# A change to a kernel

A Trainium2 kernel in Tile for eight cores. Each change is traced through the code before it is run; then its result is given, and at the end why.

## The inputs

From the reference program:

~~~python
D_MODEL = 1024
BATCH = 1
SEQ = 1024
DEPTH = 1
DEC_BATCH = 1
DEC_SEQ = 2048
PAST_LEN = 128
FOURIER_GROUPS = 4
FOURIER_GROUP_DIM = 128
FOURIER_WIDTH = FOURIER_GROUPS * FOURIER_GROUP_DIM
N_HEADS = 8
N_KV_HEADS = 2
HEAD_DIM = 64
ATTN_WIDTH = N_HEADS * HEAD_DIM
KV_WIDTH = N_KV_HEADS * HEAD_DIM
WINDOW = 128
BLOCK = 128
N_BUCKETS = 32
MAX_DISTANCE = 128
MIX_WIDTH = FOURIER_WIDTH + ATTN_WIDTH
IN_WIDTH = FOURIER_WIDTH + ATTN_WIDTH + 2 * KV_WIDTH
N_EXPERTS = 16
CAPACITY_FACTOR = 2
D_EXPERT = 1024
EPS = 1e-6
kernel_name = "hybrid_fnet_swa_ec_encoder"
_drawn_inputs = setup_float32
def setup_float32(seed: int = 0) -> dict:
    key = jax.random.key(0)
    ks = jax.random.split(key, 16)
    f32 = jnp.float32
    nrm = lambda k, shape, scale: jax.random.normal(k, shape, f32) * scale
    return {
        "x_prompt": nrm(ks[0], (BATCH, SEQ, D_MODEL), 1.0),
        "x_sample": nrm(ks[1], (DEC_BATCH, DEC_SEQ, D_MODEL), 1.0),
        "w_in": nrm(ks[2], (DEPTH, D_MODEL, IN_WIDTH), D_MODEL ** -0.5),
        "w_fourier": nrm(ks[3], (DEPTH, FOURIER_GROUPS, FOURIER_GROUP_DIM, FOURIER_GROUP_DIM), FOURIER_GROUP_DIM ** -0.5),
        "attn_sink": nrm(ks[4], (DEPTH, N_HEADS), 0.5),
        "rel_bias": nrm(ks[5], (N_BUCKETS, N_HEADS), 0.1),
        "w_out": nrm(ks[6], (DEPTH, MIX_WIDTH, D_MODEL), MIX_WIDTH ** -0.5),
        "norm_mix": 1.0 + nrm(ks[7], (DEPTH, D_MODEL), 0.02),
        "norm_ffn": 1.0 + nrm(ks[8], (DEPTH, D_MODEL), 0.02),
        "w_router": nrm(ks[9], (DEPTH, D_MODEL, N_EXPERTS), D_MODEL ** -0.5),
        "w_gate": nrm(ks[10], (DEPTH, N_EXPERTS, D_MODEL, D_EXPERT), D_MODEL ** -0.5),
        "w_up": nrm(ks[11], (DEPTH, N_EXPERTS, D_MODEL, D_EXPERT), D_MODEL ** -0.5),
        "w_down": nrm(ks[12], (DEPTH, N_EXPERTS, D_EXPERT, D_MODEL), D_EXPERT ** -0.5),
        "norm_final": 1.0 + nrm(ks[13], (D_MODEL,), 0.02),
    }
def setup_float32(seed=0):
    import zlib
    import numpy as np
    out = dict(_drawn_inputs(seed))
    spreads = {}
    factors = {'attn_sink': 8.0,
     'rel_bias': 5.646,
     'norm_mix': 4.055,
     'norm_ffn': 3.86,
     'norm_final': 2.745}
    for name, (base, spread) in spreads.items():
        noise = np.random.default_rng([zlib.crc32(name.encode()), seed]).standard_normal(out[name].shape)
        drawn = base * np.exp(spread * noise) if base else spread * noise
        out[name] = __import__('jax').numpy.asarray(drawn.astype(out[name].dtype))
    for name, factor in factors.items():
        out[name] = (out[name] * factor).astype(out[name].dtype)
    return out
def setup_inputs():
    return {k: jnp.asarray(v).astype(jnp.bfloat16) for k, v in setup_float32(0).items()}
~~~

## The kernel

This version passes the check below. Parts that the changes do not touch are left out, as marked.

~~~python
import ml_dtypes
import numpy as np
import concourse.bass as bass
import concourse.libnrt as libnrt
from concourse import mybir
from concourse.libnrt import PhysicalAddress
from concourse.kernels.custom_comms.operand import get_peer_info
BF = mybir.dt.bfloat16
F16 = mybir.dt.float16
F32 = mybir.dt.float32
U32 = mybir.dt.uint32
AF = mybir.ActivationFunctionType
ALU = mybir.AluOpType
AX = mybir.AxisListType
EPS = 1e-6
NEG = -1e30
GROUPS = [list(range(8))]
KM = 15
NIT = 6
SLO = -101.0
SHI = 0.5
def input_shard_spec():
    e = (None, ("core_a", "core_b", "hbm"), None, None)
    return {"w_gate": e, "w_up": e, "w_down": e}
def t5_bucket(rel):
    ret = np.where(rel > 0, 16, 0)
    n = np.abs(rel)
    large = 8 + (np.log(np.maximum(n, 1).astype(np.float32) / np.float32(8)) / np.float32(np.log(16.0)) * np.float32(8)).astype(np.int32)
    large = np.minimum(large, 15)
    return ret + np.where(n < 8, n, large)
def make_consts():
    c = {}
# ... lines 33 to 38 left out
    for core in range(8):
# ... lines 40 to 47 left out
    R, q = p // 16, p % 16
# ... lines 49 to 60 left out
    oh = np.zeros((33, 512), np.float32)
    oh[t5_bucket(rel), np.arange(512)] = 1
# ... lines 63 to 69 left out
    c["iota"] = np.tile(np.arange(256), (128, 1)).astype(np.float16)
# ... lines 71 to 89 left out
    for it in range(NIT):
# ... lines 91 to 93 left out
def kernel(tc, ins, outs):
    nc = tc.nc
    C = make_consts()
    K = {n: nc.inline_tensor(a, name="cst_" + n) for n, a in C.items()}
    pid = nc.partition_id()
    xp, xs = ins["x_prompt"][0], ins["x_sample"][0]
    Hd = [nc.dram_tensor("h_p", [1024, 1024], F16), nc.dram_tensor("h_s", [2048, 1024], F16)]
    Pd = [[nc.dram_tensor("p_p", [1024, 1024], BF)],
          [nc.dram_tensor("p_s0", [2048, 512], BF), nc.dram_tensor("p_s1", [2048, 512], BF)]]
    bd = nc.dram_tensor("bias_d", [8, 512], BF)
# ... lines 104 to 107 left out
    pb = ctx.enter_context(tc.sbuf_pool(name="mid", bufs=1))
    wg0 = ctx.enter_context(tc.sbuf_pool(name="wg0", bufs=1))
    psp = ctx.enter_context(tc.psum_pool(name="ps", bufs=8))
    def ps(shape, dt=F32):
        return psp.tile(shape, dt, tag="bank", name="bank")
    alt = [0]
    def evac(out, in_, eng=None):
        alt[0] += 1
        e = eng or ("v" if alt[0] % 2 else "s")
        if e == "v":
            return nc.vector.tensor_copy(out, in_)
        return nc.scalar.copy(out, in_)
    pacm = tc.sbuf_pool(name="ph1", bufs=1)
    pa = pacm.__enter__()
    def cload(pool, name, shape, dt, src=None, eng=None):
        t = pool.tile(shape, dt, name="c_" + name)
        (eng or nc.sync).dma_start(out=t[:], in_=K[name][:, :] if src is None else src)
        return t
    XS = [pa.tile([128, 8, 128], BF, name="XSp"), pa.tile([128, 8, 256], BF, name="XSs")]
    XC = [pa.tile([128, 8, 384], BF, name="XCp"), pa.tile([128, 8, 512], BF, name="XCs")]
    WI = pa.tile([128, 8, 1280], BF, name="WI")
    WG = WI[:].bitcast(F16)
    wi = ins["w_in"][0].rearrange("(k p) n -> p k n", p=128)
    def tload(dst, src):
        nc.sync.dma_start_transpose(out=dst, in_=src)
# ... lines 133 to 136 left out
    RB = pa.tile([33, 8], BF, name="RB")
# ... lines 138 to 140 left out
    gm = pa.tile([128, 8], BF, name="gm")
# ... lines 142 to 146 left out
    WF = pa.tile([128, 4, 128], BF, name="WF")
    nc.scalar.dma_start(out=WF[:], in_=ins["w_fourier"][0].rearrange("g c d -> c g d"))
    TW = pa.tile([128, 3, 3, 128], F16, name="TW")
# ... lines 150 to 152 left out
    sink = cp.tile([128, 8], BF, name="sink")
# ... lines 154 to 159 left out
    WO = pb.tile([128, 8, 1024], BF, name="WO", tag="big")
    nc.sync.dma_start(out=WO[:], in_=ins["w_out"][0].rearrange("(k p) n -> p k n", p=128))
    XR = cp.tile([128, 3, 1024], BF, name="XR")
# ... lines 163 to 165 left out
    GF = cp.tile([128, 1024], BF, name="GF")
    nc.sync.dma_start(out=GF[:], in_=ins["norm_ffn"][:, :].to_broadcast([128, 1024]))
    WR = cp.tile([128, 8, 16], BF, name="WR")
    nc.sync.dma_start(out=WR[:], in_=ins["w_router"][0].rearrange("(k p) e -> p k e", p=128))
    pfx = cload(cp, "pfx", [128, 512], F16, eng=nc.sync)
    steps = cload(cp, "steps", [128, NIT * 2 * KM], F32, eng=nc.sync)
    iota = cload(cp, "iota", [128, 256], F16, eng=nc.sync)
    val = cload(cp, "val", [128, 2 * 24 * 4], F16, eng=nc.sync)
    scan = cload(cp, "scan", [128, 96], F32, eng=nc.sync)
    GL = cp.tile([128, 1024], BF, name="GL")
    nc.sync.dma_start(out=GL[:], in_=ins["norm_final"][:].unsqueeze(0).to_broadcast([128, 1024]))
    W = {}
    chain = []
    def bulk(out, in_):
        i = nc.sync.dma_start(out=out, in_=in_)
        if len(chain) >= 2:
            tc.add_manual_dep(i.ins, chain[-2].ins.name, mybir.DependencyInfo(mybir.DependencyClass.Sync, mybir.DependencyReason.DATA), reason="bulk loads in pairs")
        chain.append(i)
    def wload(pool, n, e):
        t = pool.tile([128, 8, 1024], BF, name=f"{n}{e}")
        src = ins["w_" + n][0, e].rearrange("(k p) n -> p k n", p=128)
        for c in range(0, 8, 2):
            bulk(t[:, c:c + 2, :], src[:, c:c + 2, :])
        W[n, e] = t
    wload(wg0, "gate", 0)
    Z = pa.tile([128, 512], BF, name="Z")
# ... lines 192 to 195 left out
    epst = cp.tile([128, 1], F32, name="epst")
    nc.vector.memset(epst[:], EPS)
    mhalf = cp.tile([128, 1], F32, name="mhalf")
    nc.vector.memset(mhalf[:], -0.5)
    onesb = pa.tile([128, 128], BF, name="onesb")
    nc.vector.memset(onesb[:], 1.0 / 1024)
    gmf = pa.tile([128, 8], F32, name="gmf")
    nc.vector.tensor_copy(gmf[:], gm[:])
    sinkf = cp.tile([128, 8], F32, name="sinkf")
    nc.vector.tensor_scalar(sinkf[:], sink[:], -1.0, None, ALU.mult)
    pt = ps([8, 512])
    nc.tensor.matmul(pt[:], lhsT=RB[:, :], rhs=oneh[:, :], start=True, stop=True)
    bsb = pa.tile([8, 512], BF, name="bsb")
    nc.vector.tensor_copy(bsb[:], pt[:])
    nc.gpsimd.dma_start(out=bd[:, :], in_=bsb[:])
    B1 = pb.tile([128, 8, 384], BF, name="B1", tag="g6", bufs=2)
    src = bd[:, :]
    BQ = pa.tile([128, 8, 384], BF, name="BQ", tag="SQ", bufs=2)
    nc.gpsimd.dma_start(out=BQ[:], in_=bass.AP(tensor=src.tensor, offset=src.offset, ap=[[1, 128], [512, 8], [1, 384]]))
    CW = pa.tile([128, 4, 256], F16, name="CW")
    RBC = {}
    RTC = {}
    def stats(nm, X, n, tok):
        pt = ps([128, n])
        nt = n // 128
        if tok:
            pt2 = ps([128, 2 * nt])
        for kh in range(2):
            SQ = pa.tile([128, 4, n], BF, name="SQ" + nm, tag="SQ", bufs=2)
# ... lines 225 to 232 left out
        r = pa.tile([128, n], F32, name="rb" + nm)
# ... lines 234 to 236 left out
        if tok:
            r = pa.tile([128, nt], F32, name="rt" + nm)
# ... lines 239 to 251 left out
        pt = ps([128, 512])
# ... lines 253 to 255 left out
        pt = ps([128, 384])
        nc.tensor.matmul(pt[:], lhsT=flip[:], rhs=BQ[:, h, :], start=True, stop=True)
        evac(B1[:, h, :], pt[:])
    Y = pb.tile([128, 3, 2, 512], F16, name="Y", tag="g6", bufs=2)
    def fourier(seq):
        n = 128 * (1 + seq)
        zfT = pa.tile([128, 4, n], F16, name=f"zfT{seq}")
# ... lines 263 to 267 left out
        for t in range(seq, 1 + 2 * seq):
            l = t - seq
            UV = pa.tile([128, 2, 4, 128], F16, name="UV", tag="UV", bufs=2)
# ... lines 271 to 287 left out
    def qkv(seq):
        nq, nk = (128, 384) if seq == 0 else (256, 512)
        X, rb, rt = XC[seq], RBC[f"c{seq}"], RTC[f"c{seq}"]
        qT[seq] = pb.tile([128, 4, nq], F16, name=f"qT{seq}", tag="g4", bufs=4)
        KV = pb.tile([128, 3, nk], F16, name=f"KV{seq}", tag="g4", bufs=4)
        kT[seq] = (KV[:, 0, :], KV[:, 2, :])
        V[seq] = KV[:, 1, :].rearrange("p (t d) -> p t d", d=128)
        pt = ps([128, nk])
# ... lines 296 to 310 left out
    A = [pb.tile([128, 1, 8, 64], F16, name="Ap"), pb.tile([128, 2, 8, 64], F16, name="As")]
    def attend(seq):
        heads = [(b, h) for b in range(1 + seq) for h in range(8)]
        st = {}
        blk = {}
        def score(i):
            b, h = heads[i]
            if h == 0:
                nm = cp.tile([128, 8], F32, name="nm", tag="nm", bufs=2)
                den = cp.tile([128, 8], F32, name="den", tag="den", bufs=2)
                blk[b] = (nm, den)
            nm, den = blk[b]
            m, par, s = h // 2, h % 2, h // 4
            rows = slice(64 * par, 64 * par + 64)
            ed = {(0, 0): [(0, 0), (1, 256)], (1, 0): [(2, 0)], (1, 1): [(3, 256)]}[seq, b]
            sp = ps([128, 384])
            nc.tensor.matmul(sp[:], lhsT=qT[seq][rows, m, b * 128:(b + 1) * 128], rhs=kT[seq][s ^ par][rows, b * 128:b * 128 + 384], start=True, stop=False)
            for j, (v, c) in enumerate(ed):
                nc.tensor.matmul(sp[:, c:c + 128], lhsT=ident[:], rhs=edge[:, v, :], start=False, stop=j == len(ed) - 1)
            tt = pb.tile([128, 384], F32, name="tt", tag="tt", bufs=3)
            nc.vector.tensor_tensor_reduce(tt[:], sp[:], B1[:, h, :], -1.0, sinkf[:, h:h + 1], ALU.add, ALU.min, accum_out=nm[:, h:h + 1])
            P = pb.tile([128, 384], F16, name="P", tag="P", bufs=4)
            nc.scalar.activation(P[:], tt[:], AF.Exp, bias=nm[:, h:h + 1], scale=-1.0, accum_out=den[:, h:h + 1])
            st[i] = P
        def trans(i):
            P = st.pop(i)
            tp = ps([128, 3, 128], F16)
            for j in range(3):
                nc.tensor.transpose(tp[:, j, :], P[:, j * 128:(j + 1) * 128], ident[:])
            PT = pb.tile([128, 3, 128], F16, name="PT", tag="PT", bufs=3)
            evac(PT[:], tp[:], "s" if i % 8 in (1, 4, 6) else "v")
            st[i, "t"] = PT
        def apply(i):
            b, h = heads[i]
            s = h // 4
            PT = st.pop((i, "t"))
            if h == 0:
                blk[b, "o"] = ps([128, 8, 64])
            op = blk[b, "o"]
            for j in range(3):
                nc.tensor.matmul(op[:, h, :], lhsT=PT[:, j, :], rhs=V[seq][:, b + j, s * 64:s * 64 + 64], start=j == 0, stop=j == 2)
            if h == 7:
                nm, den = blk[b]
                ex = cp.tile([128, 8], F32, name="ex", tag="ex", bufs=2)
                nc.vector.tensor_tensor(ex[:], nm[:], sinkf[:], ALU.subtract)
                nc.scalar.activation(ex[:], ex[:], AF.Exp)
                nc.vector.tensor_tensor(den[:], den[:], ex[:], ALU.add)
                nc.vector.reciprocal(den[:], den[:])
                nc.vector.tensor_tensor(A[seq][:, b], op[:], den[:].unsqueeze(2).to_broadcast([128, 8, 64]), ALU.mult)
        for i in range(len(heads) + 3):
            if 2 <= i < len(heads) + 2:
                trans(i - 2)
            if i >= 3:
                apply(i - 3)
            if i < len(heads):
                score(i)
            yield
    YR = {}
    AR = {}
    def send(seq):
        if seq == 0:
            YR[0] = pb.tile([128, 1024], F16, name="YRp")
            AR[0] = pb.tile([128, 512], F16, name="ARp")
        else:
            YR[1] = pb.tile([128, 2, 1024], F16, name="YRs", tag="g4", bufs=4)
            AR[1] = pb.tile([128, 1024], F16, name="ARs")
        with tc.collective(replica_groups=GROUPS, shared_outs=[YR[seq][:], AR[seq][:]], sems=2, stream=f"s{seq}") as cc:
            s0, s1 = cc.sems
            i0 = 0
            if seq == 0:
                i0 += cc.remote_dma_broadcast_einops(YR[0][:], Y[:, 0].rearrange("p r f -> p (r f)"), remote_sem=s0, rearrange="R (S q) f -> S (R q) f")
            else:
                for i in range(2):
                    i0 += cc.remote_dma_broadcast_einops(YR[1][64 * i:64 * i + 64], Y[:, 1 + i].rearrange("p r f -> p (r f)"), remote_sem=s0, rearrange="R (S G q) f -> S (R q) G f", sizes={"G": 2})
            i1 = cc.remote_dma_broadcast_einops(AR[seq][:], A[seq][:].rearrange("p t h d -> p (t h d)"), remote_sem=s1, rearrange="R (S q) f -> S (R q) f")
            cc.wait_inc(s0, i0, acquire=[YR[seq][:]])
            cc.wait_inc(s1, i1, acquire=[AR[seq][:]])
    X1 = cp.tile([128, 3, 1024], F32, name="X1")
    SL = cp.tile([128, 3, 2, 16], F32, name="SL")
    ssx = cp.tile([128, 3, 2], F32, name="ssx")
    RS = [cp.tile([128, 8, 2, 2], F32, name="RSp"), cp.tile([128, 8, 4, 2], F32, name="RSs")]
    H2 = {}
    def rstd_of(ss, out):
        nc.gpsimd.tensor_scalar(out, ss, 1.0 / 1024, EPS, ALU.mult, ALU.add)
        nc.gpsimd.tensor_tensor(out, out, mhalf[:], ALU.pow)
    def mid(seq):
        nt = 1 + seq
        N = 128 * nt
        MT = pb.tile([128, 8, N], F16, name="MT", tag="MT")
        for m in range(4):
            pt = ps([128, N])
            for G in range(nt):
                if seq == 0:
                    o = pt[:]
                    ys = [YR[0][:, r * 512 + m * 128:r * 512 + m * 128 + 128] for r in range(2)]
                    ds = [d2[:, r * 128:(r + 1) * 128] for r in range(2)]
                else:
                    o = pt[:].rearrange("p (x q) -> p x q", q=16)[:, :, 8 * G:8 * G + 8]
                    ys = [YR[1][:, G, r * 512 + m * 128:r * 512 + m * 128 + 128] for r in range(2)]
                    ds = [d2[:, 256 + r * 128:256 + (r + 1) * 128].rearrange("p (x q) -> p x q", q=8) for r in range(2)]
                for r in range(2):
                    nc.tensor.matmul(o, lhsT=ys[r], rhs=ds[r], start=r == 0, stop=r == 1)
            evac(MT[:, m, :], pt[:])
        yield
        for i in range(nt):
            t = seq + i
            pt = ps([128, 4, 128], F16)
            for k in range(4):
                nc.tensor.transpose(pt[:, k, :], AR[seq][:, i * 512 + k * 128:i * 512 + (k + 1) * 128], ident[:])
            evac(MT[:, 4:8, i * 128:(i + 1) * 128], pt[:])
        yield
        for i in range(nt):
            t = seq + i
            for n in range(2):
                pt = ps([128, 512])
                for k in range(8):
                    nc.tensor.matmul(pt[:], lhsT=MT[:, k, i * 128:(i + 1) * 128], rhs=WO[:, k, n * 512:(n + 1) * 512], start=k == 0, stop=k == 7)
                nc.vector.tensor_tensor(X1[:, t, n * 512:(n + 1) * 512], pt[:], XR[:, t, n * 512:(n + 1) * 512], ALU.add)
                junk = pb.tile([128, 512], BF, name="junk_s", tag="junk")
                nc.scalar.activation(junk[:], X1[:, t, n * 512:(n + 1) * 512], AF.Square, accum_out=ssx[:, t, n:n + 1])
                yield
        for i in range(nt):
            t = seq + i
            rs = cp.tile([128, 1], F32, name="rsx", tag="rsx", bufs=2)
            nc.vector.tensor_tensor(rs[:], ssx[:, t, 0:1], ssx[:, t, 1:2], ALU.add)
            nc.scalar.activation(rs[:], rs[:], AF.Ln, bias=epst[:], scale=1.0 / 1024)
            nc.scalar.activation(rs[:], rs[:], AF.Exp, scale=-0.5)
            yield
            H2[t] = cp.tile([128, 1024], F16, name="H2", tag="H2", bufs=2)
            nc.vector.scalar_tensor_tensor(H2[t][:], X1[:, t, :], rs[:], GF[:], ALU.mult, ALU.mult)
            yield
        hTs = []
        for i in range(nt):
            t = seq + i
            pt = ps([128, 8, 128], F16)
            for k in range(8):
                nc.tensor.transpose(pt[:, k, :], H2[t][:, k * 128:(k + 1) * 128], ident[:])
            hT = pb.tile([128, 8, 128], F16, name="h2T", tag="h2T", bufs=2)
            evac(hT[:, 0:4], pt[:, 0:4], "s")
            evac(hT[:, 4:8], pt[:, 4:8], "v")
            hTs.append(hT)
            yield
        shs = []
        for i in range(nt):
# ... lines 455 to 458 left out
            mx = cp.tile([128, 1], F32, name="lmx", tag="lmx", bufs=2)
            nc.vector.reduce_max(mx[:], lg[:], axis=AX.X)
            sh = cp.tile([128, 16], F32, name="lsh", tag="lsh", bufs=2)
            nc.vector.tensor_scalar(sh[:], lg[:], mx[:], None, ALU.subtract)
            e = cp.tile([128, 16], F32, name="lex", tag="lex", bufs=2)
            sm = cp.tile([128, 1], F32, name="lsm", tag="lsm", bufs=2)
            nc.scalar.activation(e[:], sh[:], AF.Exp, accum_out=sm[:])
            ls = cp.tile([128, 1], F32, name="lls", tag="lls", bufs=2)
            nc.scalar.activation(ls[:], sm[:], AF.Ln)
            shs.append((sh, e, sm, ls))
            yield
        for i in range(nt):
            t = seq + i
            sh, e, sm, ls = shs[i]
            nc.vector.reciprocal(sm[:], sm[:])
            nc.vector.tensor_scalar(SL[:, t, 1, :], e[:], sm[:], None, ALU.mult)
            nc.vector.tensor_scalar(SL[:, t, 0, :], sh[:], ls[:], -100.0, ALU.subtract, ALU.max)
        with tc.collective(replica_groups=GROUPS, shared_outs=[Hd[seq][:, :], RS[seq][:]], sems=2, stream=f"s{seq}") as cc:
            s0, s1 = cc.sems
            inc0 = cc.remote_dma_broadcast_einops(RS[seq][:], SL[:, seq:seq + nt].rearrange("p t v (S e) -> p (t v) S e", S=8), remote_sem=s0, rearrange="R p t S e -> S p R t e")
            inc1 = 0
            for i in range(nt):
                o = Hd[seq][:, :].rearrange("(r t p) f -> t r p f", r=8, t=nt)[i]
                inc1 += cc.remote_dma_broadcast_einops(o, H2[seq + i][:], remote_sem=s1, repeat="R p f -> S R p f")
            cc.wait_inc(s0, inc0, acquire=[RS[seq][:]])
            cc.wait_inc(s1, inc1, acquire=[Hd[seq][:, :]])
        yield
    GT, IX = {}, {}
    p3 = cp
    def topk(seq):
        nt = 1 + seq
        ncol = 8 * nt
        cap = 128 * nt
        n = f"{seq}"
        s = p3.tile([128, 2, ncol], F32, name="s" + n)
        nc.vector.tensor_copy(s[:].rearrange("p e (t r) -> p e t r", t=nt), RS[seq][:].rearrange("p r (t v) e -> p e t r v", v=2)[:, :, :, :, 0])
        lo = p3.tile([128, 2], F32, name="lo" + n)
        nc.vector.memset(lo[:], SLO)
        hi = p3.tile([128, 2], F32, name="hi" + n)
        for it in range(NIT):
            T = p3.tile([128, 2, KM], F32, name="T", tag="T", bufs=2)
            nc.vector.tensor_tensor(T[:], steps[:, it * 2 * KM:(it + 1) * 2 * KM].rearrange("p (e m) -> p e m", e=2), lo[:].unsqueeze(2).to_broadcast([128, 2, KM]), ALU.add)
            M = p3.tile([128, 2, KM, ncol], F16, name="M", tag="M", bufs=1)
            nc.vector.tensor_tensor(M[:], s[:].unsqueeze(2).to_broadcast([128, 2, KM, ncol]), T[:].unsqueeze(3).to_broadcast([128, 2, KM, ncol]), ALU.is_ge)
            yield
            pt = ps([128, 2 * KM, ncol])
            nc.tensor.matmul(pt[:].rearrange("p a b -> p (a b)"), lhsT=pfx[:, 384:512], rhs=M[:].rearrange("p e m c -> p (e m c)"), start=True, stop=True)
            cnt = p3.tile([128, 2, KM], F32, name="cnt", tag="cnt", bufs=2)
            nc.vector.tensor_reduce(cnt[:].rearrange("p e m -> p (e m)"), pt[:], axis=AX.X, op=ALU.add)
            nc.vector.tensor_scalar(cnt[:], cnt[:], cap - 0.5, None, ALU.is_ge)
            mst = p3.tile([128, 2], F32, name="mst", tag="mst", bufs=2)
            nc.vector.tensor_reduce(mst[:], cnt[:], axis=AX.X, op=ALU.add)
            step = float(np.float32((SHI - SLO) / (KM + 1) ** (it + 1)))
            nc.vector.scalar_tensor_tensor(lo[:], mst[:], step, lo[:], ALU.mult, ALU.add)
        nc.vector.tensor_scalar(hi[:], lo[:], step, None, ALU.add)
        sel = p3.tile([128, 2, 2, ncol], F16, name="sel" + n)
        inc = p3.tile([128, 2, 2, ncol], F32, name="inc" + n)
        ge = p3.tile([128, 2, ncol], F32, name="ge" + n)
        nc.vector.tensor_tensor(sel[:, 0], s[:], hi[:].unsqueeze(2).to_broadcast([128, 2, ncol]), ALU.is_ge)
        nc.vector.tensor_tensor(ge[:], s[:], lo[:].unsqueeze(2).to_broadcast([128, 2, ncol]), ALU.is_ge)
        nc.vector.tensor_tensor(sel[:, 1], ge[:], sel[:, 0], ALU.subtract)
        sc = scan[:, 0:32] if seq == 0 else scan[:, 32:96]
        nc.vector.tensor_tensor_scan(inc[:].rearrange("p a e c -> p (a e c)"), sc, sel[:].rearrange("p a e c -> p (a e c)"), 0.0, ALU.mult, ALU.add)
        exc = p3.tile([128, 2, 2, ncol], F16, name="exc" + n)
        nc.vector.tensor_tensor(exc[:], inc[:], sel[:], ALU.subtract)
        tot = p3.tile([128, 4], F16, name="tot" + n)
        nc.vector.tensor_copy(tot[:], inc[:].rearrange("p a e c -> p (a e) c")[:, :, ncol - 1])
        yield
        pt = ps([128, 4 * ncol + 4])
# ... lines 528 to 532 left out
        pos = p3.tile([128, 4 * ncol + 4], F32, name="pos" + n)
# ... lines 534 to 540 left out
        nc.vector.tensor_tensor(pe, pe, pg, ALU.add)
        nc.vector.tensor_scalar(ge[:], ge[:], -4096.0, 4096.0, ALU.mult, ALU.add)
        nc.vector.tensor_tensor(pe, pe, ge[:], ALU.add)
        v0 = 0 if seq == 0 else 64
        vt = val[:, v0:v0 + 8 * ncol].rearrange("p (e c v) -> p e c v", e=2, v=4)
        gx = p3.tile([128, 2, ncol], F32, name="gx" + n)
        nc.vector.tensor_copy(gx[:].rearrange("p e (t r) -> p e t r", t=nt), RS[seq][:].rearrange("p r (t v) e -> p e t r v", v=2)[:, :, :, :, 1])
        nc.vector.tensor_copy(vt[:, :, :, 2], gx[:])
        nc.vector.tensor_tensor(vt[:, :, :, 3], gx[:], vt[:, :, :, 2], ALU.subtract)
        yield
        for e in range(2):
            pts = [ps([128, 4]) for _ in range(nt)]
            for c in range(ncol):
                oh = p3.tile([128, cap], F16, name="oh", tag="oh", bufs=4)
                (nc.gpsimd if c % 4 == 2 else nc.vector).tensor_scalar(oh[:], iota[:, 0:cap], pe[:, e, c:c + 1], None if c % 4 != 2 else 0.0, ALU.is_equal, ALU.bypass if c % 4 != 2 else ALU.add)
                for q in range(nt):
                    nc.tensor.matmul(pts[q][:], lhsT=oh[:, q * 128:(q + 1) * 128], rhs=vt[:, e, c, :], start=c == 0, stop=c == ncol - 1)
                if c % 4 == 3:
                    yield
            for q in range(nt):
                g4 = p3.tile([128, 4], F32, name=f"g4_{seq}{e}{q}")
                nc.vector.tensor_copy(g4[:], pts[q][:])
                ix = p3.tile([128, 1], U32, name=f"ix_{seq}{e}{q}")
                nc.vector.scalar_tensor_tensor(ix[:], g4[:, 0:1], 128.0, g4[:, 1:2], ALU.mult, ALU.add)
                gt = p3.tile([128, 1], F32, name=f"gt_{seq}{e}{q}")
                nc.vector.tensor_tensor(gt[:], g4[:, 2:3], g4[:, 3:4], ALU.add)
                IX[seq, e, q] = ix
                GT[seq, e, q] = gt
            gather(seq, e)
    HT = {}
    XT = {}
    def gather(seq, e):
        for q in range(1 + seq):
            xe = pb.tile([128, 1024], F16, name="xe", tag="g6", bufs=2)
            nc.gpsimd.indirect_dma_start(out=xe[:], out_offset=None, in_=Hd[seq][:, :], in_offset=bass.IndirectOffsetOnAxis(ap=IX[seq, e, q][:, 0:1], axis=0))
            XT[seq, e, q] = xe
    def gateup(seq, e):
        nt = 1 + seq
        N = 128 * nt
        xT = pb.tile([128, 8, N], F16, name="xT", tag="g4", bufs=4)
        for q in range(nt):
            xe = XT[seq, e, q]
            pt = ps([128, 8, 128], F16)
            for k in range(8):
                nc.tensor.transpose(pt[:, k, :], xe[:, k * 128:(k + 1) * 128], ident[:])
            evac(xT[:, 0:4, q * 128:(q + 1) * 128], pt[:, 0:4], "s")
            evac(xT[:, 4:8, q * 128:(q + 1) * 128], pt[:, 4:8], "v")
        hT = pb.tile([128, 8, N], BF, name="hidT", tag="g4", bufs=4)
        pend = []
        def act(f, pg, pu):
            sg = pb.tile([128, N], F32, name="sg", tag="tt", bufs=3)
            nc.scalar.activation(sg[:], pg[:], AF.Silu)
            nc.vector.tensor_tensor(hT[:, f, :], sg[:], pu[:], ALU.mult)
        HT[seq, e] = hT
        yield
        for f in range(8):
            pg = ps([128, N])
            for k in range(8):
                nc.tensor.matmul(pg[:], lhsT=W["gate", e][:, k, f * 128:(f + 1) * 128], rhs=xT[:, k, :], start=k == 0, stop=k == 7)
            pu = ps([128, N])
            for k in range(8):
                nc.tensor.matmul(pu[:], lhsT=W["up", e][:, k, f * 128:(f + 1) * 128], rhs=xT[:, k, :], start=k == 0, stop=k == 7)
            if pend:
                act(*pend.pop())
            pend.append((f, pg, pu))
            yield
        act(*pend.pop())
    def down(seq, e, half):
        w = 1024 if seq == 0 else 512
        prev = None
        for q in range(1 + seq):
            if seq == 0:
                ye = pb.tile([128, w], BF, name="ye", tag="junk")
            else:
                ye = pb.tile([128, w], BF, name="ye", tag="P", bufs=4)
            for n in range(w // 512):
                pt = ps([128, 512])
                c = half * 512 + n * 512
                for f in range(8):
                    nc.tensor.matmul(pt[:], lhsT=HT[seq, e][:, f, q * 128:(q + 1) * 128], rhs=W["down", e][:, f, c:c + 512], start=f == 0, stop=f == 7)
                nc.scalar.activation(ye[:, n * 512:n * 512 + 256], pt[:, 0:256], AF.Copy, scale=GT[seq, e, q][:])
                nc.vector.tensor_scalar(ye[:, n * 512 + 256:(n + 1) * 512], pt[:, 256:512], GT[seq, e, q][:], None, ALU.mult)
            i = nc.gpsimd.indirect_dma_start(out=Pd[seq][half][:, :], out_offset=bass.IndirectOffsetOnAxis(ap=IX[seq, e, q][:, 0:1], axis=0), in_=ye[:], in_offset=None, compute_op=ALU.add)
            if prev is not None:
                tc.declare_no_dep(i.ins, prev.ins, reason="one expert's slots name distinct rows")
            prev = i
            yield
    def partials(cc, sems, seq, half, MO):
        nt = 1 + seq
        D = Pd[seq][half][:, :]
        for t in range(nt):
            if seq == 0:
                inc = cc.remote_dma_broadcast_einops(MO[:, t], D, remote_sem=sems[t], rearrange="R (S p) f -> S p R f")
            else:
                inc = cc.remote_dma_broadcast_einops(MO[:, t], D.rearrange("(S t p) f -> t S p f", S=8, t=nt)[t], remote_sem=sems[t], rearrange="R S p f -> S p R f")
            cc.wait_inc(sems[t], inc, acquire=[MO[:, t]])
    def fold(seq, half, MO, t):
        w = 1024 // (1 + seq)
        for n in range(w // 512):
            pt = ps([128, 512])
            for r in range(8):
                nc.tensor.matmul(pt[:], lhsT=ident[:], rhs=MO[:, t, r, n * 512:(n + 1) * 512], start=r == 0, stop=r == 7)
            c = half * 512 + n * 512
            nc.vector.tensor_tensor(X1[:, seq + t, c:c + 512], X1[:, seq + t, c:c + 512], pt[:], ALU.add)
            junk = pb.tile([128, 512], BF, name="junk3", tag="junk")
            nc.scalar.activation(junk[:], X1[:, seq + t, c:c + 512], AF.Square, accum_out=ssf[:, seq + t, c // 512:c // 512 + 1])
    ssf = cp.tile([128, 3, 2], F32, name="ssf")
    def final(t):
        rs = cp.tile([128, 1], F32, name="rsf", tag="rsx", bufs=2)
        nc.vector.tensor_tensor(rs[:], ssf[:, t, 0:1], ssf[:, t, 1:2], ALU.add)
        rstd_of(rs[:], rs[:])
        FO = cp.tile([128, 1024], BF, name="FO", tag="H2", bufs=2)
        nc.vector.scalar_tensor_tensor(FO[:], X1[:, t, :], rs[:], GL[:], ALU.mult, ALU.mult)
        return FO
    def store(t, F, r):
        if t == 0:
            o = outs[0][0].rearrange("(h S q) d -> S h q d", h=8, S=8)[r]
        else:
            o = outs[1][0].rearrange("(h i S q) d -> i S h q d", h=8, i=2, S=8)[t - 1, r]
        (nc.sync if r % 2 else nc.scalar).dma_start(out=o, in_=F[:, r, :])
    def to_rank0(cc, sem, F, FO):
        for arm in tc.SwitchCoreId([mybir.EngineType.Pool]):
            r = arm.logical % 8
            pas = [PhysicalAddress.from_phys(libnrt.logical_to_physical_core_id(arm.logical - r + q, arm.node_id_4), node_id=arm.node_id_4) for q in range(8)]
            pi = get_peer_info(arm.pa, pas[0])
            cc.remote_dma(F[:, r, :], FO[:], remote_sem=sem, pid=pi.peer_pid, routing_id=pi.peer_routing_id, dma_engine_mask=pi.peer_dma_mask)
            if r == 0:
                n = sum(bin(get_peer_info(q, pas[0]).peer_dma_mask).count("1") for q in pas)
                cc.wait_inc(sem, n, acquire=[F[:]])
    def run(g, n=None):
        c = 0
        while n is None or c < n:
            try:
                next(g)
            except StopIteration:
                return False
            c += 1
        return True
    def weave(*gs):
        live = [[g, a, 0.0] for g, a in gs]
        while live:
            for it in list(live):
                it[2] += it[1]
                while it[2] >= 1:
                    it[2] -= 1
                    if not run(it[0], 1):
                        live.remove(it)
                        break
    fourier(0)
# ... lines 690 to 695 left out
    qkv(1)
    pacm.__exit__(None, None, None)
    pw = ctx.enter_context(tc.sbuf_pool(name="pw", bufs=1, reuse_waits="tile"))
    wload(pw, "up", 0)
    wload(pw, "down", 0)
    for n in ("gate", "up", "down"):
        wload(pw, n, 1)
    ET = mybir.EngineType
    with tc.manual_schedule(engines={ET.PE, ET.DVE, ET.Activation, ET.Pool}):
        at, mi, tk = attend(1), mid(0), topk(0)
        run(at, 3)
        for _ in range(10):
            run(mi, 1)
            run(at, 1)
        run(mi)
        run(at)
        send(1)
        run(tk, 4)
        weave((mid(1), 1.0), (tk, 0.8))
        g0 = gateup(0, 0)
        run(g0, 3)
        def moe0():
            yield from g0
            yield from gateup(0, 1)
            yield from down(0, 0, 0)
            yield from down(0, 1, 0)
        weave((topk(1), 1.0), (moe0(), 1.0))
    if True:
        run(gateup(1, 0))
        MP = pb.tile([128, 1, 8, 1024], BF, name="MP", tag="big")
        with tc.collective(replica_groups=GROUPS, shared_outs=[MP[:]], sems=1, stream="s0") as cc:
            partials(cc, cc.sems, 0, 0, MP)
        fold(0, 0, MP, 0)
        FO = final(0)
        FP = pb.tile([128, 8, 1024], BF, name="FP", tag="big")
        with tc.collective(replica_groups=GROUPS, shared_outs=[FP[:]], sems=1, stream="s0") as cc:
            inc = cc.remote_dma_broadcast_einops(FP[:], FO[:], remote_sem=cc.sems[0], repeat="R p f -> S p R f")
            cc.wait_inc(cc.sems[0], inc, acquire=[FP[:]])
        for r in range(8):
            store(0, FP, r)
        run(gateup(1, 1))
        MO = [pw.tile([128, 2, 8, 512], BF, name="MO", tag=t) for t in ("gate1", "up0")]
        F = [wg0.tile([128, 8, 1024], BF, name="F1", tag="gate0"), pw.tile([128, 8, 1024], BF, name="F2", tag="up1")]
# ... lines 739 to 741 left out
        with tc.collective(replica_groups=GROUPS, shared_outs=[MO[0][:], MO[1][:], F[0][:], F[1][:]], sems=6, stream="s1") as cc:
            run(down(1, 0, 0))
            run(down(1, 1, 0))
            partials(cc, cc.sems[0:2], 1, 0, MO[0])
            run(down(1, 0, 1))
            run(down(1, 1, 1))
            partials(cc, cc.sems[2:4], 1, 1, MO[1])
            for t in range(2):
                fold(1, 0, MO[0], t)
            for t in range(2):
                fold(1, 1, MO[1], t)
                FO = final(1 + t)
                to_rank0(cc, cc.sems[4 + t], F[t], FO)
# ... lines 755 to 759 left out
~~~

## The check

Each version is built for the chip and then run in the instruction-level simulator with its race detector on. The run must end, and the outputs must be finite and agree with the reference within bounds. A version can fail by a data race, a semaphore race, a deadlock, NaN or inf, wrong values, a read of memory that it has not written, or a refusal by the build. The simulator fills memory that was never written with NaN and refuses most reads of bytes that still belong to an earlier tile. Tile gives a tile its slot at its first write; tiles of one tag take their slots in the order in which the code first writes them, while other ready work may be reordered; a deadlock over slots is found when the kernel is built. The race detector takes semaphore waits and drains, with what follows from them, as order. Queue order serves between TensorE's matmuls and transposes, except in the row-tile case below; on another engine it does not order a compute instruction's write after an earlier compute instruction's read, whatever the distance. It also counts as data races, when nothing orders them, two engines on one PSUM bank and 32-partition quadrant, reads included; two matmuls from different row tiles of one tiling mode into one bank and quadrant; and two Pool instructions in which different Q7 cores both read or both write the same 16 partitions, the cores being counted from each operand's start partition. A wait on an engine's compute instruction covers its earlier compute instructions. Most reads of SBUF or PSUM bytes last written under another tensor's name are refused, padding included.

## Change 1, to the kernel above

~~~diff
--- before.py
+++ after.py
@@ -17,8 +17,8 @@
 GROUPS = [list(range(8))]
 KM = 15
 NIT = 6
-SLO = -101.0
-SHI = 0.5
+SLO = -127.0
+SHI = 1.0
 def input_shard_spec():
     e = (None, ("core_a", "core_b", "hbm"), None, None)
     return {"w_gate": e, "w_up": e, "w_down": e}
@@ -357,32 +357,32 @@
                 nc.vector.tensor_tensor(den[:], den[:], ex[:], ALU.add)
                 nc.vector.reciprocal(den[:], den[:])
                 nc.vector.tensor_tensor(A[seq][:, b], op[:], den[:].unsqueeze(2).to_broadcast([128, 8, 64]), ALU.mult)
-        for i in range(len(heads) + 3):
+        for i in range(len(heads) + 4):
+            if i < len(heads):
+                score(i)
             if 2 <= i < len(heads) + 2:
                 trans(i - 2)
-            if i >= 3:
-                apply(i - 3)
-            if i < len(heads):
-                score(i)
+            if i >= 4:
+                apply(i - 4)
             yield
     YR = {}
     AR = {}
+    def send_y(cc, sem, seq):
+        if seq == 0:
+            return cc.remote_dma_broadcast_einops(YR[0][:], Y[:, 0].rearrange("p r f -> p (r f)"), remote_sem=sem, rearrange="R (S q) f -> S (R q) f")
+        n = 0
+        for i in range(2):
+            n += cc.remote_dma_broadcast_einops(YR[1][64 * i:64 * i + 64], Y[:, 1 + i].rearrange("p r f -> p (r f)"), remote_sem=sem, rearrange="R (S G q) f -> S (R q) G f", sizes={"G": 2})
+        return n
+    def send_a(cc, sem, seq):
+        return cc.remote_dma_broadcast_einops(AR[seq][:], A[seq][:].rearrange("p t h d -> p (t h d)"), remote_sem=sem, rearrange="R (S q) f -> S (R q) f")
     def send(seq):
-        if seq == 0:
-            YR[0] = pb.tile([128, 1024], F16, name="YRp")
-            AR[0] = pb.tile([128, 512], F16, name="ARp")
-        else:
-            YR[1] = pb.tile([128, 2, 1024], F16, name="YRs", tag="g4", bufs=4)
-            AR[1] = pb.tile([128, 1024], F16, name="ARs")
+        YR[0] = pb.tile([128, 1024], F16, name="YRp")
+        AR[0] = pb.tile([128, 512], F16, name="ARp")
         with tc.collective(replica_groups=GROUPS, shared_outs=[YR[seq][:], AR[seq][:]], sems=2, stream=f"s{seq}") as cc:
             s0, s1 = cc.sems
-            i0 = 0
-            if seq == 0:
-                i0 += cc.remote_dma_broadcast_einops(YR[0][:], Y[:, 0].rearrange("p r f -> p (r f)"), remote_sem=s0, rearrange="R (S q) f -> S (R q) f")
-            else:
-                for i in range(2):
-                    i0 += cc.remote_dma_broadcast_einops(YR[1][64 * i:64 * i + 64], Y[:, 1 + i].rearrange("p r f -> p (r f)"), remote_sem=s0, rearrange="R (S G q) f -> S (R q) G f", sizes={"G": 2})
-            i1 = cc.remote_dma_broadcast_einops(AR[seq][:], A[seq][:].rearrange("p t h d -> p (t h d)"), remote_sem=s1, rearrange="R (S q) f -> S (R q) f")
+            i0 = send_y(cc, s0, seq)
+            i1 = send_a(cc, s1, seq)
             cc.wait_inc(s0, i0, acquire=[YR[seq][:]])
             cc.wait_inc(s1, i1, acquire=[AR[seq][:]])
     X1 = cp.tile([128, 3, 1024], F32, name="X1")
@@ -393,10 +393,12 @@
     def rstd_of(ss, out):
         nc.gpsimd.tensor_scalar(out, ss, 1.0 / 1024, EPS, ALU.mult, ALU.add)
         nc.gpsimd.tensor_tensor(out, out, mhalf[:], ALU.pow)
-    def mid(seq):
+    MTs, PJ = {}, {}
+    def mid_y(seq):
         nt = 1 + seq
         N = 128 * nt
         MT = pb.tile([128, 8, N], F16, name="MT", tag="MT")
+        MTs[seq] = MT
         for m in range(4):
             pt = ps([128, N])
             for G in range(nt):
@@ -411,33 +413,45 @@
                 for r in range(2):
                     nc.tensor.matmul(o, lhsT=ys[r], rhs=ds[r], start=r == 0, stop=r == 1)
             evac(MT[:, m, :], pt[:])
-        yield
+            if m % 2:
+                yield
         for i in range(nt):
-            t = seq + i
+            for n in range(2):
+                pt = ps([128, 512])
+                for k in range(4):
+                    nc.tensor.matmul(pt[:], lhsT=MT[:, k, i * 128:(i + 1) * 128], rhs=WO[:, k, n * 512:(n + 1) * 512], start=k == 0, stop=False)
+                PJ[seq, i, n] = pt
+                yield
+    def mid_a(seq):
+        nt = 1 + seq
+        MT = MTs[seq]
+        for i in range(nt):
             pt = ps([128, 4, 128], F16)
             for k in range(4):
                 nc.tensor.transpose(pt[:, k, :], AR[seq][:, i * 512 + k * 128:i * 512 + (k + 1) * 128], ident[:])
-            evac(MT[:, 4:8, i * 128:(i + 1) * 128], pt[:])
+            nc.scalar.copy(MT[:, 4:6, i * 128:(i + 1) * 128], pt[:, 0:2])
+            nc.vector.tensor_copy(MT[:, 6:8, i * 128:(i + 1) * 128], pt[:, 2:4])
         yield
         for i in range(nt):
             t = seq + i
             for n in range(2):
-                pt = ps([128, 512])
-                for k in range(8):
-                    nc.tensor.matmul(pt[:], lhsT=MT[:, k, i * 128:(i + 1) * 128], rhs=WO[:, k, n * 512:(n + 1) * 512], start=k == 0, stop=k == 7)
-                nc.vector.tensor_tensor(X1[:, t, n * 512:(n + 1) * 512], pt[:], XR[:, t, n * 512:(n + 1) * 512], ALU.add)
+                pt = PJ[seq, i, n]
+                c = slice(n * 512, (n + 1) * 512)
+                for k in range(4, 8):
+                    nc.tensor.matmul(pt[:], lhsT=MT[:, k, i * 128:(i + 1) * 128], rhs=WO[:, k, c], start=False, stop=k == 7)
+                nc.vector.tensor_tensor(X1[:, t, c], pt[:], XR[:, t, c], ALU.add)
                 junk = pb.tile([128, 512], BF, name="junk_s", tag="junk")
-                nc.scalar.activation(junk[:], X1[:, t, n * 512:(n + 1) * 512], AF.Square, accum_out=ssx[:, t, n:n + 1])
+                nc.scalar.activation(junk[:], X1[:, t, c], AF.Square, accum_out=ssx[:, t, n:n + 1])
+                nc.vector.tensor_tensor(pt[:], X1[:, t, c], GF[:, c], ALU.mult)
                 yield
-        for i in range(nt):
-            t = seq + i
             rs = cp.tile([128, 1], F32, name="rsx", tag="rsx", bufs=2)
             nc.vector.tensor_tensor(rs[:], ssx[:, t, 0:1], ssx[:, t, 1:2], ALU.add)
             nc.scalar.activation(rs[:], rs[:], AF.Ln, bias=epst[:], scale=1.0 / 1024)
             nc.scalar.activation(rs[:], rs[:], AF.Exp, scale=-0.5)
             yield
             H2[t] = cp.tile([128, 1024], F16, name="H2", tag="H2", bufs=2)
-            nc.vector.scalar_tensor_tensor(H2[t][:], X1[:, t, :], rs[:], GF[:], ALU.mult, ALU.mult)
+            nc.vector.tensor_scalar(H2[t][:, 0:512], PJ[seq, i, 0][:], rs[:], None, ALU.mult)
+            nc.scalar.activation(H2[t][:, 512:1024], PJ[seq, i, 1][:], AF.Copy, scale=rs[:])
             yield
         hTs = []
         for i in range(nt):
@@ -473,16 +487,17 @@
             nc.vector.reciprocal(sm[:], sm[:])
             nc.vector.tensor_scalar(SL[:, t, 1, :], e[:], sm[:], None, ALU.mult)
             nc.vector.tensor_scalar(SL[:, t, 0, :], sh[:], ls[:], -100.0, ALU.subtract, ALU.max)
-        with tc.collective(replica_groups=GROUPS, shared_outs=[Hd[seq][:, :], RS[seq][:]], sems=2, stream=f"s{seq}") as cc:
-            s0, s1 = cc.sems
-            inc0 = cc.remote_dma_broadcast_einops(RS[seq][:], SL[:, seq:seq + nt].rearrange("p t v (S e) -> p (t v) S e", S=8), remote_sem=s0, rearrange="R p t S e -> S p R t e")
-            inc1 = 0
-            for i in range(nt):
-                o = Hd[seq][:, :].rearrange("(r t p) f -> t r p f", r=8, t=nt)[i]
-                inc1 += cc.remote_dma_broadcast_einops(o, H2[seq + i][:], remote_sem=s1, repeat="R p f -> S R p f")
-            cc.wait_inc(s0, inc0, acquire=[RS[seq][:]])
-            cc.wait_inc(s1, inc1, acquire=[Hd[seq][:, :]])
         yield
+    def send_rs(cc, sem, seq):
+        nt = 1 + seq
+        return cc.remote_dma_broadcast_einops(RS[seq][:], SL[:, seq:seq + nt].rearrange("p t v (S e) -> p (t v) S e", S=8), remote_sem=sem, rearrange="R p t S e -> S p R t e")
+    def send_h(cc, sem, seq):
+        nt = 1 + seq
+        n = 0
+        for i in range(nt):
+            o = Hd[seq][:, :].rearrange("(r t p) f -> t r p f", r=8, t=nt)[i]
+            n += cc.remote_dma_broadcast_einops(o, H2[seq + i][:], remote_sem=sem, repeat="R p f -> S R p f")
+        return n
     GT, IX = {}, {}
     p3 = cp
     def topk(seq):
@@ -495,20 +510,32 @@
         lo = p3.tile([128, 2], F32, name="lo" + n)
         nc.vector.memset(lo[:], SLO)
         hi = p3.tile([128, 2], F32, name="hi" + n)
+        T = [p3.tile([128, KM], F32, name=f"T{e}", tag=f"T{e}") for e in range(2)]
+        base = p3.tile([128, 2, KM], F32, name="base", tag="base")
+        M = [p3.tile([128, KM, ncol], F16, name=f"M{e}", tag=f"M{e}") for e in range(2)]
+        cnt = [p3.tile([128, KM], F32, name=f"cnt{e}", tag=f"cnt{e}") for e in range(2)]
+        mst = p3.tile([128, 2], F32, name="mst", tag="mst")
+        def stp(it):
+            return steps[:, it * 2 * KM:(it + 1) * 2 * KM].rearrange("p (e m) -> p e m", e=2)
+        for e in range(2):
+            nc.vector.tensor_scalar(T[e][:], stp(0)[:, e], SLO, None, ALU.add)
         for it in range(NIT):
-            T = p3.tile([128, 2, KM], F32, name="T", tag="T", bufs=2)
-            nc.vector.tensor_tensor(T[:], steps[:, it * 2 * KM:(it + 1) * 2 * KM].rearrange("p (e m) -> p e m", e=2), lo[:].unsqueeze(2).to_broadcast([128, 2, KM]), ALU.add)
-            M = p3.tile([128, 2, KM, ncol], F16, name="M", tag="M", bufs=1)
-            nc.vector.tensor_tensor(M[:], s[:].unsqueeze(2).to_broadcast([128, 2, KM, ncol]), T[:].unsqueeze(3).to_broadcast([128, 2, KM, ncol]), ALU.is_ge)
-            yield
-            pt = ps([128, 2 * KM, ncol])
-            nc.tensor.matmul(pt[:].rearrange("p a b -> p (a b)"), lhsT=pfx[:, 384:512], rhs=M[:].rearrange("p e m c -> p (e m c)"), start=True, stop=True)
-            cnt = p3.tile([128, 2, KM], F32, name="cnt", tag="cnt", bufs=2)
-            nc.vector.tensor_reduce(cnt[:].rearrange("p e m -> p (e m)"), pt[:], axis=AX.X, op=ALU.add)
-            nc.vector.tensor_scalar(cnt[:], cnt[:], cap - 0.5, None, ALU.is_ge)
-            mst = p3.tile([128, 2], F32, name="mst", tag="mst", bufs=2)
-            nc.vector.tensor_reduce(mst[:], cnt[:], axis=AX.X, op=ALU.add)
             step = float(np.float32((SHI - SLO) / (KM + 1) ** (it + 1)))
+            for e in range(2):
+                nc.vector.tensor_tensor(M[e][:], s[:, e].unsqueeze(1).to_broadcast([128, KM, ncol]), T[e][:].unsqueeze(2).to_broadcast([128, KM, ncol]), ALU.is_ge)
+            if it < NIT - 1:
+                nc.gpsimd.tensor_tensor(base[:], stp(it + 1), lo[:].unsqueeze(2).to_broadcast([128, 2, KM]), ALU.add)
+            yield
+            pts = [ps([128, KM, ncol]) for e in range(2)]
+            for e in range(2):
+                nc.tensor.matmul(pts[e][:].rearrange("p a b -> p (a b)"), lhsT=pfx[:, 384:512], rhs=M[e][:].rearrange("p m c -> p (m c)"), start=True, stop=True)
+            for e in range(2):
+                nc.vector.tensor_reduce(cnt[e][:], pts[e][:], axis=AX.X, op=ALU.add)
+            for e in range(2):
+                nc.vector.tensor_scalar(cnt[e][:], cnt[e][:], cap - 0.5, 0.0, ALU.is_ge, ALU.add, accum_out=mst[:, e:e + 1])
+            if it < NIT - 1:
+                for e in range(2):
+                    nc.vector.scalar_tensor_tensor(T[e][:], mst[:, e:e + 1].to_broadcast([128, KM]), step, base[:, e], ALU.mult, ALU.add)
             nc.vector.scalar_tensor_tensor(lo[:], mst[:], step, lo[:], ALU.mult, ALU.add)
         nc.vector.tensor_scalar(hi[:], lo[:], step, None, ALU.add)
         sel = p3.tile([128, 2, 2, ncol], F16, name="sel" + n)
@@ -548,14 +575,24 @@
         nc.vector.tensor_copy(vt[:, :, :, 2], gx[:])
         nc.vector.tensor_tensor(vt[:, :, :, 3], gx[:], vt[:, :, :, 2], ALU.subtract)
         yield
+        npool = 1 + seq
+        ohp = {}
+        for e in range(2):
+            for c in range(ncol - npool, ncol):
+                oh = pb.tile([128, cap], F16, name="ohp", tag="P", bufs=4)
+                nc.gpsimd.tensor_scalar(oh[:], iota[:, 0:cap], pe[:, e, c:c + 1], 0.0, ALU.is_equal, ALU.add)
+                ohp[e, c] = oh
         for e in range(2):
             pts = [ps([128, 4]) for _ in range(nt)]
             for c in range(ncol):
-                oh = p3.tile([128, cap], F16, name="oh", tag="oh", bufs=4)
-                (nc.gpsimd if c % 4 == 2 else nc.vector).tensor_scalar(oh[:], iota[:, 0:cap], pe[:, e, c:c + 1], None if c % 4 != 2 else 0.0, ALU.is_equal, ALU.bypass if c % 4 != 2 else ALU.add)
+                if (e, c) in ohp:
+                    oh = ohp[e, c]
+                else:
+                    oh = p3.tile([128, cap], F16, name="oh", tag="oh", bufs=4)
+                    nc.vector.tensor_scalar(oh[:], iota[:, 0:cap], pe[:, e, c:c + 1], None, ALU.is_equal)
                 for q in range(nt):
                     nc.tensor.matmul(pts[q][:], lhsT=oh[:, q * 128:(q + 1) * 128], rhs=vt[:, e, c, :], start=c == 0, stop=c == ncol - 1)
-                if c % 4 == 3:
+                if c % 8 == 7:
                     yield
             for q in range(nt):
                 g4 = p3.tile([128, 4], F32, name=f"g4_{seq}{e}{q}")
@@ -569,10 +606,14 @@
             gather(seq, e)
     HT = {}
     XT = {}
+    XE = []
     def gather(seq, e):
+        if not XE:
+            XE.extend(pb.tile([128, 3, 1024], F16, name="XE", tag="g6", bufs=2) for _ in range(2))
         for q in range(1 + seq):
-            xe = pb.tile([128, 1024], F16, name="xe", tag="g6", bufs=2)
-            nc.gpsimd.indirect_dma_start(out=xe[:], out_offset=None, in_=Hd[seq][:, :], in_offset=bass.IndirectOffsetOnAxis(ap=IX[seq, e, q][:, 0:1], axis=0))
+            i = {(0, 0, 0): 0, (0, 1, 0): 1, (1, 0, 0): 2, (1, 0, 1): 3, (1, 1, 0): 4, (1, 1, 1): 5}[seq, e, q]
+            xe = XE[i // 3][:, i % 3, :]
+            nc.gpsimd.indirect_dma_start(out=xe, out_offset=None, in_=Hd[seq][:, :], in_offset=bass.IndirectOffsetOnAxis(ap=IX[seq, e, q][:, 0:1], axis=0))
             XT[seq, e, q] = xe
     def gateup(seq, e):
         nt = 1 + seq
@@ -597,6 +638,7 @@
             pg = ps([128, N])
             for k in range(8):
                 nc.tensor.matmul(pg[:], lhsT=W["gate", e][:, k, f * 128:(f + 1) * 128], rhs=xT[:, k, :], start=k == 0, stop=k == 7)
+            yield
             pu = ps([128, N])
             for k in range(8):
                 nc.tensor.matmul(pu[:], lhsT=W["up", e][:, k, f * 128:(f + 1) * 128], rhs=xT[:, k, :], start=k == 0, stop=k == 7)
@@ -657,8 +699,8 @@
             o = outs[0][0].rearrange("(h S q) d -> S h q d", h=8, S=8)[r]
         else:
             o = outs[1][0].rearrange("(h i S q) d -> i S h q d", h=8, i=2, S=8)[t - 1, r]
-        (nc.sync if r % 2 else nc.scalar).dma_start(out=o, in_=F[:, r, :])
-    def to_rank0(cc, sem, F, FO):
+        (nc.scalar if r % 2 and t == 2 else nc.sync).dma_start(out=o, in_=F[:, r, :])
+    def to_rank0(cc, sem, F, FO, waits=()):
         for arm in tc.SwitchCoreId([mybir.EngineType.Pool]):
             r = arm.logical % 8
             pas = [PhysicalAddress.from_phys(libnrt.logical_to_physical_core_id(arm.logical - r + q, arm.node_id_4), node_id=arm.node_id_4) for q in range(8)]
@@ -666,7 +708,8 @@
             cc.remote_dma(F[:, r, :], FO[:], remote_sem=sem, pid=pi.peer_pid, routing_id=pi.peer_routing_id, dma_engine_mask=pi.peer_dma_mask)
             if r == 0:
                 n = sum(bin(get_peer_info(q, pas[0]).peer_dma_mask).count("1") for q in pas)
-                cc.wait_inc(sem, n, acquire=[F[:]])
+                for sw, Fw in waits:
+                    cc.wait_inc(sw, n, acquire=[Fw[:]])
     def run(g, n=None):
         c = 0
         while n is None or c < n:
@@ -676,6 +719,11 @@
                 return False
             c += 1
         return True
+    def lim(g, n):
+        for _ in range(n):
+            if not run(g, 1):
+                return
+            yield
     def weave(*gs):
         live = [[g, a, 0.0] for g, a in gs]
         while live:
@@ -702,24 +750,43 @@
         wload(pw, n, 1)
     ET = mybir.EngineType
     with tc.manual_schedule(engines={ET.PE, ET.DVE, ET.Activation, ET.Pool}):
-        at, mi, tk = attend(1), mid(0), topk(0)
-        run(at, 3)
-        for _ in range(10):
-            run(mi, 1)
-            run(at, 1)
-        run(mi)
-        run(at)
-        send(1)
-        run(tk, 4)
-        weave((mid(1), 1.0), (tk, 0.8))
-        g0 = gateup(0, 0)
-        run(g0, 3)
-        def moe0():
-            yield from g0
-            yield from gateup(0, 1)
-            yield from down(0, 0, 0)
-            yield from down(0, 1, 0)
-        weave((topk(1), 1.0), (moe0(), 1.0))
+        YR[1] = pb.tile([128, 2, 1024], F16, name="YRs", tag="g4", bufs=4)
+        AR[1] = pb.tile([128, 1024], F16, name="ARs")
+        with tc.collective(replica_groups=GROUPS, shared_outs=[YR[1][:], AR[1][:], RS[0][:], RS[1][:], Hd[0][:, :], Hd[1][:, :]], sems=6, stream="s1") as cc:
+            sy, sa, sr0, sh0, sr1, sh1 = cc.sems
+            ny = send_y(cc, sy, 1)
+            at = attend(1)
+            def mid0():
+                yield from mid_y(0)
+                yield from mid_a(0)
+            mi = mid0()
+            run(at, 4)
+            while run(mi, 1):
+                run(at, 1)
+            nr0 = send_rs(cc, sr0, 0)
+            run(at)
+            na = send_a(cc, sa, 1)
+            nh0 = send_h(cc, sh0, 0)
+            cc.wait_inc(sy, ny, acquire=[YR[1][:]])
+            cc.wait_inc(sr0, nr0, acquire=[RS[0][:]])
+            tk = topk(0)
+            weave((mid_y(1), 1.0), (lim(tk, 7), 1.0))
+            cc.wait_inc(sa, na, acquire=[AR[1][:]])
+            run(mid_a(1))
+            nr1 = send_rs(cc, sr1, 1)
+            nh1 = send_h(cc, sh1, 1)
+            cc.wait_inc(sh0, nh0, acquire=[Hd[0][:, :]])
+            run(tk)
+            g0 = gateup(0, 0)
+            run(g0, 3)
+            cc.wait_inc(sr1, nr1, acquire=[RS[1][:]])
+            cc.wait_inc(sh1, nh1, acquire=[Hd[1][:, :]])
+            def moe0():
+                yield from g0
+                yield from gateup(0, 1)
+                yield from down(0, 0, 0)
+                yield from down(0, 1, 0)
+            weave((topk(1), 1.0), (moe0(), 2.0))
     if True:
         run(gateup(1, 0))
         MP = pb.tile([128, 1, 8, 1024], BF, name="MP", tag="big")
@@ -751,7 +818,7 @@
             for t in range(2):
                 fold(1, 1, MO[1], t)
                 FO = final(1 + t)
-                to_rank0(cc, cc.sems[4 + t], F[t], FO)
+                to_rank0(cc, cc.sems[4 + t], F[t], FO, [] if t == 0 else [(cc.sems[4 + q], F[q]) for q in range(2)])
         for t in range(2):
             for r in range(8):
                 store(1 + t, F[t], r)
~~~

### Trace

1. Hunks in order.
- `SLO`, `SHI` become -127 and 1.0.
- `attend`: score, then trans, then `apply(i - 4)`; tags `P`, `PT`, `nm`, `den`, bank.
- `send` splits into `send_y` and `send_a`; it now allocates only `YR[0]` and `AR[0]`.
- `mid` splits into `mid_y` (leaves open accumulations in `PJ`) and `mid_a`; H2 is formed from PSUM.
- `send_rs` and `send_h` leave `mid`.
- `topk` search is split per expert, with `base` on Pool and `accum_out` into `mst`.
- One-hots `ohp` are built on Pool in tag `P`.
- `gather` writes slices of two `XE` tiles in tag `g6`.
- `gateup` gains a yield; `store` changes queues; `to_rank0` defers its waits.
- The main schedule sits in one collective with six semaphores on `s1`.

2. Search constants. The range is 128, so `step` is 8, 0.5, ... down to 2^-17. `lo` starts at -127, and each sum is a multiple of 2^-17 below 128, which fits in 24 bits. The new order `mst*step + (steps + lo)` therefore equals the old `steps + (lo + mst*step)` exactly, provided `steps` follows `SHI - SLO`; its lines in make_consts are left out. Log-probabilities lie in [-100, 0], inside [-127, 1]. The last bucket grows from about 6.0e-6 to 7.6e-6, which hardly changes how ties fall.

3. Attend. At i=0..3 only scores and trans(0), trans(1) run. At i=4: score(4), trans(2), apply(0). Live `P` tiles after a score are i, i-1, i-2, three of four slots. Live `PT` tiles after trans(i-2) are i-2, i-3, i-4: three of three, and apply(i-4) frees one before the next trans. The last trip is i=19: apply(15), whose PT came from trans(15) at i=17. `blk[0]` lasts to apply(7) at i=11 while score(8) takes the second nm/den pair; only two blocks exist. The counts close.

4. YR and AR. `YR[1]` is now the fifth g4 tile after qT0, KV0, qT1, KV1. Can its write wait for ever? `attend(0)` is the last reader of qT0 and KV0, and neither depends on YR[1]; the call itself is in left-out lines. `mid_y(0)` needs `YR[0]`, which the earlier version also read without a printed send. `Y[:, 1 + i]` comes from fourier(1), which uses the `pa` pool, closed before this block. So Y is written before send_y.

5. Collective order on Pool: send_y, send_rs(0), send_a, send_h(0), wait sy, wait sr0, topk(0)'s base operations, wait sa, send_rs(1), send_h(1), wait sh0, topk(0)'s tail and gathers, wait sr1, wait sh1. Does any wait precede the send that feeds it on a peer? sy, sr0, sa and sh0 all have their sends before the first wait. send_rs(1) and send_h(1) need mid_a(1), which needs sy and sa and, through topk(0)'s first steps written ahead of it on the same engines, sr0. No cycle across cores appears. Each semaphore has one wait, whose count is the return value of its own sends; no two payloads share one.

6. Acquires against reads: `YR[1]` is acquired before mid_y(1), `RS[0]` before topk(0), `AR[1]` before mid_a(1), `Hd[0]` before `run(tk)`. `lim(tk, 7)` stops at the yield after `tot`: six iteration yields plus one. No gather runs there. The gathers of topk(1) come after sh1. Each read has its acquire.

7. PJ banks. mid_y(1) holds four open groups while topk takes two banks a trip and one evacuation bank may be live: seven of eight. If slots rotated strictly, PJ's banks would block the ninth tile. But the earlier `blk[b, "o"]` stays live across many score and transpose tiles, so slots come from whichever are free. In mid0 the live set is two PJ, one or two op and the current tile. Later, gateup has at most four banks and topk(1) two. All within eight.

8. Is an open group in PJ broken by other matmuls? The Trainium skill's page on PSUM says first_mm clears only the 2 KiB bank of its output, and PJ tiles own their banks. `start=False` at k=4 in mid_a therefore adds to k=0..3. MT's rows 0:4 were written in mid_y and rows 4:8 in mid_a; tag `MT` is taken by seq 1 only after seq 0's last matmul. WO is unchanged.

9. `nc.vector.tensor_tensor(pt[:], X1..., GF..., ALU.mult)` writes fp32 PSUM from two SBUF inputs starting at partition 0: the Trainium skill's page on PSUM permits 4-byte VectorE writes. It follows VectorE's own read of pt. H2's halves are read by VectorE from PJ 0 and ScalarE from PJ 1, in different banks. The `pt[:, 0:2]` and `pt[:, 2:4]` copies do share a bank between two engines, but they are accesses to one tile, which the framework serialises with semaphores. Algebra: x1·gf·rs equals the former product.

10. H2 has two slots. H2[0] is read by send_h(0); H2[1] takes the other, and H2[2] needs H2[0] back. send_h(0) is issued on Pool before any wait in the block and needs only peers' readiness, so its completion does not depend on H2[2]. `SL` rows sent for seq 0 are disjoint from rows 1:3 written later.

11. topk tiles. `T[e]` starts as steps+SLO, `lo` is memset to SLO. Trip 0 writes `base` from step row 1 and old `lo`; T is then rebuilt from `mst` and `base`; `lo` is updated last. Trip 5 skips base and T. `lo` is read by Pool and later written by VectorE, a cross-engine pair that generated semaphores cover. `accum_out` with op1 ADD sums 0/1 values in fp32 into `mst`, both columns written before use. Pool's operands are SBUF and start at partition 0, so no cores overlap. topk(1) reuses tags T0, M0, cnt0 after topk(0) has wholly run.

12. ohp: topk(0) takes two P slots, topk(1) four, of four; attend's P tiles are finished and topk(0)'s are released by matmuls issued earlier on TensorE. `ye` for seq 0 uses `junk`; seq 1's `ye` comes after. 256 F16 elements are 512 B, below P's existing 1024.

13. XE: 3·1024·2 = 6144 B, the same as B1 and Y. XE[0] holds indices 0,1,2, XE[1] 3,4,5. Both slots become free once send_y has read Y and attend(1) has read B1, both before the gathers. Each slice is filled by its own gather before the transposes, under the name XE.

14. `to_rank0`: at t=0 no wait; at t=1 rank 0 waits sems 4 and 5 for n each, acquiring F[0] and F[1] before the stores. The counts match one send per rank per semaphore.

15. mid_a no longer defines `N`; the left-out logits lines could use it, but the printed ones do not.

16. No fault was established. The riskiest access is the reopened accumulation in `PJ` while topk takes banks; it closes because each PJ tile owns a bank and the live total is seven. Some risk stays in releases of sent tiles inside an open collective. The forecast is a pass.

Verdict before the run: it passes the check (chance of passing: 75 in 100).

### Result

The version passed the check.

## Why change 1 passed

A near version failed with a data race:

~~~text
concourse.bass_interp.WorkerRaceCondition: Worker process crashed during simulation: 1 (exit code 1), 2 (exit code 1), 3 (exit code 1), 4 (exit code 1), 5 (exit code 1), 6 (exit code 1), 7 (exit code 1), 8 (exit code 1)
Worker 1 raised bass_rust.RaceCondition: Multi-core race on h_p: prior op issued by core 0, current op issued by core 0 (detected on core 0)
READ(h_p) without proper synchronization with prior op WRITE(h_p) that updates collective_5_88 to 2, but this READ only waited on collective_5_88 >= 0. The current op is SDMA packet #6 on SWDGE queue 0 (qPoolDynamic) engine 0.
[cut]
~~~

From that version to this one:

~~~diff
--- before.py
+++ after.py
@@ -720,4 +720,9 @@
             c += 1
         return True
+    def lim(g, n):
+        for _ in range(n):
+            if not run(g, 1):
+                return
+            yield
     def weave(*gs):
         live = [[g, a, 0.0] for g, a in gs]
@@ -766,5 +771,5 @@
             cc.wait_inc(sr0, nr0, acquire=[RS[0][:]])
             tk = topk(0)
-            weave((mid_y(1), 1.0), (tk, 1.0))
+            weave((mid_y(1), 1.0), (lim(tk, 7), 1.0))
             cc.wait_inc(sa, na, acquire=[AR[1][:]])
             run(mid_a(1))
~~~

The riskiest access is topk(0)'s gather, the `nc.gpsimd.indirect_dma_start` with `in_=Hd[seq][:, :]`, which reads `h_p` after all cores, this one included, have pushed rows into it with `send_h`. `cc.wait_inc` by default executes nothing. It announces the count, and this core's reads and writes of the `acquire=` buffers wait for it only if they come later in the code. So `cc.wait_inc(sh0, nh0, acquire=[Hd[0][:, :]])` must be written before the gather.

`lim(tk, 7)` keeps that order. topk(0) yields once in each of six search trips and a seventh time after `tot`, and both `gather` calls lie beyond that. `run(tk)` resumes it only after the `sh0` line.

The near version wove `(tk, 1.0)`. `weave` runs every generator to its end, so both gathers were traced before the `sh0` announcement. Its message fits this: READ(h_p) against WRITE(h_p), "only waited on collective_5_88 >= 0", on `qPoolDynamic`. The message names neither code line, but `h_p` is `Hd[0]`: in the printed code only that gather reads it, and only `send_h(0)` writes it, raising `sh0`. Placing `send_h` before the read in the code did not help. The rule comes from the tool's meaning of `wait_inc`, and the message agrees. The Trainium skill's DMA page likewise makes the completion semaphore the only order between DMAs.

On a chip. No chip run of this version is shown, and a pass in the simulator leaves that open.

The trace in hindsight. The forecast was right. Step 6 decided it: "six iteration yields plus one" recounts to seven, and the `Hd[0]` acquire precedes `run(tk)`.

Step 5 is false where it lists "wait sy, wait sr0" in the "order on Pool": these calls themselves put no wait on Pool; they bind later accesses to the acquired buffers.

Step 16 guessed that the riskiest access is "the reopened accumulation in `PJ`"; the near run broke at the gather instead. The pass settles, for the simulator only, its doubt about "releases of sent tiles inside an open collective".

Steps 2 (`steps`), 4 (the attend(0) and send(0) calls) and 15 (logits lines) rested on left-out code.

To carry over. When a change moves `cc.wait_inc` out of a producer and interleaves generators, count the yields to the first read of each acquired buffer and check that its `wait_inc` line runs before that read is traced.
